# A change to a kernel

A Trainium2 kernel in raw Bass. Each change is traced through the code before it is run; then its result is given, and at the end why.

## The inputs

From the reference program:

~~~python
D_MODEL = 1024
BATCH = 1
SEQ = 256
DEPTH = 2
N_META = 16
BLOCK = 128
N_PAD = BLOCK - N_META
FOX_HEADS = 8
FOX_HEAD_DIM = D_MODEL // 16
FOX_WIDTH = FOX_HEADS * FOX_HEAD_DIM
GLA_HEADS = 4
GLA_WIDTH = D_MODEL // 2
GLA_DV = GLA_WIDTH // GLA_HEADS
GLA_DK = GLA_DV // 2
GLA_KWIDTH = GLA_HEADS * GLA_DK
GLA_GATE_RANK = 16
GLA_GATE_TEMP = 16.0
D_FF = ((8 * D_MODEL // 3 + 127) // 128) * 128
RMS_EPS = 1e-6
SPLIT_SIZES = (FOX_WIDTH, FOX_WIDTH, FOX_WIDTH, FOX_HEADS, GLA_KWIDTH, GLA_KWIDTH, GLA_WIDTH, GLA_GATE_RANK, GLA_WIDTH, D_MODEL, D_MODEL)
N_IN = 3 * FOX_WIDTH + FOX_HEADS + 2 * GLA_KWIDTH + 2 * GLA_WIDTH + GLA_GATE_RANK + 2 * D_MODEL
N_A_LAYERS = DEPTH // 2
N_B_LAYERS = DEPTH - N_A_LAYERS
MEM_TOKENS = 256
D_FF_2 = 2816
HEAD_DIM = 64
MEM_HEADS = 4
MEM_WIDTH = MEM_HEADS * HEAD_DIM
MLSTM_HEADS = 4
MLSTM_HEAD_DIM = 192
MLSTM_WIDTH = MLSTM_HEADS * MLSTM_HEAD_DIM
MLSTM_CHUNK = 128
CONV_WIDTH = 4
HEADS_PER_GROUP = 4
NUM_BUCKETS = 32
def setup_inputs(seed=0):
    out = dict(first_inputs(seed))
    for name, value in second_inputs(seed + 1).items():
        if name != "x":
            out[name + "_2"] = value
    return out
def setup_inputs(seed=0):
    import zlib
    import numpy as np
    out = dict(_drawn_inputs(seed))
    spreads = {}
    factors = {'g_gla_out': 2.799,
     'g_pre_ffn2': 3.656,
     'g_post_ffn2': 5.236,
     'ffn1_norm_2': 8.0,
     'ffn2_norm_2': 8.0,
     'mix_norm_2': 7.617,
     'mem_norm_2': 8.0,
     'mem_q_norm_2': 8.0,
     'mem_k_norm_2': 8.0,
     'a_h_norm_2': 41.966,
     'b_q_norm_2': 42.457,
     'kv_norm_2': 33.094,
     'kv_k_norm_2': 37.492,
     'rel_bias_2': 50.829}
    for name, (base, spread) in spreads.items():
        noise = np.random.default_rng([zlib.crc32(name.encode()), seed]).standard_normal(out[name].shape)
        drawn = base * np.exp(spread * noise) if base else spread * noise
        out[name] = __import__('jax').numpy.asarray(drawn.astype(out[name].dtype))
    for name, factor in factors.items():
        out[name] = (out[name] * factor).astype(out[name].dtype)
    return out
~~~

## The kernel

This version passes the check below. Parts that the changes do not touch are left out, as marked.

~~~python
import math
from contextlib import ExitStack
import numpy as np
import concourse.bass as bass
from concourse import mybir
F32 = mybir.dt.float32
F32R = mybir.dt.float32r
ALU = mybir.AluOpType
ACT = mybir.ActivationFunctionType
AX_X = mybir.AxisListType.X
P = 128
D = 1024
KD = D // P
SEQ = 256
N_META = 16
T1 = N_META + SEQ
# ... lines 17 to 20 left out
NEG = -1e30
RING = 7
# ... lines 23 to 28 stand in the diff
FOX_W = FOX_HEADS * HD
GLA_HEADS, GLA_DK, GLA_DV = 4, 64, 128
# ... lines 31 to 39 left out
DIL_HEADS = 4
# ... lines 41 to 108 left out
B_HEAD = [("bq", 0, s) for s in (0, 2, 4, 1)]
B_ORDER = [("bq", 0, 3), ("bq", 0, 5), ("mkv", 1, 0), ("bq", 0, 6), ("mkv", 1, 1), ("bq", 0, 7), ("mkv", 1, 2), ("mkv", 1, 3)]
B_NORMS = (B_HEAD + B_ORDER)[0:10]
B_GROUPS = [(0, (0, 1, 2)), (12, (3, 4, 5)), (None, (6,)), (24, (7,)), (None, (8,)), (28, (9,))]
B_GROUP_AT, B_GROUP_STEP = (2, 4, 5, 6, 7, 8), (1, 4, 5, 6, 7, 8)
B_UNIT_STEP, B_MEM_STEP, B_TURN_STEP = 3, 10, 10
B_IDLE, B_EARLY = 4, 4
B_ROW_AT = (4, 6, 8)
B_BANK = (0, 2, 3, 6, 1, 4, 5, 7)
# ... lines 118 to 149 left out
    for L in range(DEPTH):
# ... lines 151 to 192 left out
        self.first, self.banks = 0, 2
def weave(main, sides, count):
    count.step = 0
    for _ in main:
        count.step += 1
        for g in sides:
            next(g, None)
    for g in sides:
        for _ in g:
            for o in sides:
                if o is not g:
                    next(o, None)
# ... lines 205 to 217 left out
def program(nc, IN, out):
    ctx = ExitStack()
    sems = {}
    def S(name):
        if name not in sems:
            sems[name] = ctx.enter_context(nc.semaphore(name))
        return sems[name]
    E, A, V, G, Y = nc.tensor, nc.scalar, nc.vector, nc.gpsimd, nc.sync
    plan = weights(IN)
    UNITS = len(plan)
    AT = {key: u for u, (key, *_) in enumerate(plan)}
# ... lines 229 to 246 left out
    stat_a, stat_b, cols_a = fixed.take("stat_a", 8), fixed.take("stat_b", 8), fixed.take("cols_a", 8)
# ... lines 248 to 278 left out
    T = SEQ
# ... lines 280 to 282 left out
    k_sh = keep.take("k_sh", 6, T)
# ... lines 284 to 318 left out
    b_q = mb.take("b_q", 8, T)
    hd = mb.pair("hd", 6, T)
    b_km = mb.take("b_km", 2, T)
    b_vm = mb.take("b_vm", 2, 256)
    SSb = [mb.take(f"ssb{i}", 3 * T) for i in range(2)]
    PPb = [mb.take(f"ppb{i}", 3 * T) for i in range(3)]
    masks = CONST_AT["causal"][0]
    PTb = [mb.take(f"ptb{i}", 3 * T) for i in range(2)] + [cst[:, masks:masks + 3 * T]]
    dgb = [mb.take(f"dgb{i}", P) for i in range(2)]
# ... lines 328 to 341 left out
    bank = [ctx.enter_context(nc.psum_tensor(f"bank{i}", [P, 512], F32)) for i in range(8)]
    def C(name):
        a, w = CONST_AT[name]
        return cst[:, a:a + w]
# ... lines 346 to 357 left out
    def slab(t, u):
        _, _, rows, a, w = plan[u]
        return t[0:rows, u % RING, 0:a * w].rearrange("p (a b) -> p a b", a=a)
    def flat(t, u):
        _, _, rows, a, w = plan[u]
# ... lines 363 to 371 left out
        L, g = (i, 3) if kind == "m" else (i // 2, 1 + 4 * (i % 2))
# ... lines 373 to 396 left out
    MEM_UNITS = [(pair, i, t0, n, 2 * pair + hh, hh) for pair in range(2) for i, (t0, n) in enumerate(TOK_TILES2) for hh in range(2)]
    MEM_N = len(MEM_UNITS)
    B_UNITS_N = 2 * DIL_HEADS
# ... lines 400 to 402 left out
    def query_scale(at, pair, tile, hh):
        c0 = at + 4 * pair + 2 * tile + hh
        return rq[:, c0:c0 + 1]
# ... lines 406 to 414 stand in the diff
        pair, i, hh = n // 4, n // 2 % 2, n % 2
        return pair, i, hh, TOK_TILES2[i][0], TOK_TILES2[i][0] + P
    def mem_pair(m):
        return m // 2, m % 2, TOK_TILES2[m % 2][0]
    def b_raw(n):
        name, _, s = B_NORMS[n]
        return b_q[:, s, :] if name == "bq" else b_km[:, s, :]
    def sync_program():
# ... lines 423 to 427 left out
        for u, (key, pieces, rows, a, w) in enumerate(plan):
# ... lines 429 to 431 left out
            if u >= RING:
                Y.wait_ge(S("used"), u - RING + 1)
# ... lines 434 to 441 left out
    def gpsimd_program():
# ... lines 443 to 466 left out
        for L in range(DEPTH):
            u = AT["d", 2 * L, NF - 1]
            G.wait_ge(S("used"), u + 1)
# ... lines 470 to 479 left out
            ones = C("ones")[0:1, :].unsqueeze(1).broadcast_to([1, FOX_HEADS // 2, T1])
            for odd, r in ((0, 64), (1, 0)):
                for dst, row in ((qa, r + 1), (ka, r)):
                    G.dma_start(dst[row:row + 1, odd::2, :], ones).then_inc(S("aug"), 16)
# ... lines 484 to 489 left out
        G.wait_ge(S("used"), u + 1)
        G.dma_start(ms, IN["mem_2"][0].rearrange("(t p) d -> p t d", p=P)).then_inc(S("mem_in"), 16)
        u = AT["d", 4, NF - 1]
        G.wait_ge(S("used"), u + 1)
# ... lines 494 to 500 left out
        G.wait_ge(S("used"), u + 1)
# ... lines 502 to 509 left out
    def tensor_program():
# ... lines 511 to 518 stand in the diff
            E.wait_ge(lo_ready[u % RING], u // RING + 1)
            for k in K:
                mm(out_, w(k, 1), x(k, 0), False, False)
            for k in K:
                m = mm(out_, w(k, 0), x(k, 1), False, last and k == K[-1])
            return m
        def xin(cols):
            return lambda k, part: (xh, xl)[part][:, k, cols[0]:cols[1]]
        def slab_cols(u, c0, w):
            return lambda k, part: slab((whi, wlo)[part], u)[:, k, c0:c0 + w]
        def stat(cols, b, after=None):
# ... lines 530 to 544 left out
        def head(slabs, x, fill, stat_at=None):
            n = x(0, 0).shape[1]
            def low(k):
                E.wait_ge(S("xlo"), KD * fill + k + 1)
                for b, M, u in slabs:
                    m = mm(bank[b][0:M, 0:n], slab(whi, u)[:, k, 0:M], x(k, 1), False, k == KD - 1)
                    if k == KD - 1:
                        m.then_inc(S("used"), 1)
# ... lines 553 to 573 left out
        def next_bank():
            i = c.proj - c.first
            if c.banks == MIX_FIRST:
                before = [j for j in range(i) if MIX_BANKS[j] == MIX_BANKS[i]]
                if before:
                    E.wait_ge(S("evac"), c.first + before[-1] + 1)
# ... lines 580 to 585 left out
        def project(key, x, M=P):
# ... lines 587 to 589 left out
            products(bank[b][0:M, 0:n], u, slab_cols(u, 0, M), x).then_inc(S("used"), 1)
# ... lines 591 to 633 left out
        def ffn(F):
# ... lines 635 to 645 left out
            for j in range(J, NF):
# ... lines 647 to 673 left out
                if F == 7 and j in RES_AT:
# ... lines 675 to 679 left out
                    for k in range(4):
                        t0, d0 = N_META + q // 2 * P, 4 * (q % 2)
# ... lines 682 to 756 left out
        def mixer1(L):
            x, xq = xin(cols1), xin(out_cols1[L])
            q0, q1 = out_cols1[L]
            def main():
# ... lines 761 to 781 left out
            def gla():
# ... lines 783 to 834 left out
                for h in H:
# ... lines 836 to 849 left out
                    mm(bank[4][:, 0:T1], C("mean128"), (xa, ybuf[:, 5:7, :])[h % 2][:, 1, :], True, True).then_inc(S("go_ms"), 1)
                    yield
            tv0 = c.tv
            def fox():
# ... lines 854 to 857 left out
                for i in range(FOX_N + 3):
                    if i < FOX_N:
                        pair, tl, t0, n, h, hh, W = units[i]
# ... lines 861 to 863 left out
                        mm(bank[2][:, 0:W], qa[:, h, t0:t0 + P], ka[:, h, 0:W], True, True).then_inc(S("fox_s"), 1)
                    if 0 <= i - 2 < FOX_N:
                        pair, tl, t0, n, h, hh, W = units[i - 2]
# ... lines 867 to 875 left out
                    if 0 <= i - 3 < FOX_N:
                        pair, tl, t0, n, h, hh, W = units[i - 3]
# ... lines 878 to 883 left out
                        for st, (s0, ns) in enumerate(key_tiles(W)):
                            m = mm(bank[6][:, t0:t0 + n], fox_v(pair, st)[:, HD * hh:HD * hh + P],
                                   ybuf_pt[(i - 3) % 2][:, st * P:st * P + n], hh == 0 and st == 0, hh == 1 and s0 + ns == W)
                        m.then_inc(S("fox_pv"), 1)
                    yield
            weave(main(), [gla(), fox()], c)
            for s in range(4):
                for name in MIX_OUT[L]:
                    u, o = AT[name, L, s], ofp if name == "fo" else ogp
                    for q in range(2):
# ... lines 894 to 896 left out
                        elif s == q == 0 and name == "fo":
                            E.wait_ge(S("fox_o"), 4 * L + 4)
# ... lines 899 to 908 stand in the diff
                E.wait_ge(S("m_free"), KD * L + 6 + d % 2 + 1)
                products(bank[d][:, 0:out_cols[1] - out_cols[0]], u, slab_cols(u, 0, P), xin(out_cols)).then_inc(S("used"), 1)
        def mixer2a():
            x = xin(cols2)
            xm = lambda k, part: a_mp[part][:, k, :]
            tv0, hn0, out0 = c.tv, c.hn, c.out
            taken = lambda key: c.first + A_TAKEN[key] + 1
            def main():
# ... lines 917 to 928 left out
                for n, k in enumerate(A_CELL_ROWS):
# ... lines 930 to 945 left out
                    for d, u in enumerate(us):
                        m = mm(bank[A_BANK[d]][:, 0:T], slab(whi, u)[:, k, :], cellp[1][:, k, :], False, n == KD - 1)
                        if n == KD - 1:
                            m.then_inc(S("used"), 1)
                    yield
            def turns():
                for n, key in enumerate(A_VALUES):
                    while c.step < A_STEP[key] + 1:
                        yield
                    E.wait_ge(S("evac"), taken(key))
                    if c.tv > 0:
                        E.wait_ge(S("tv_c"), c.tv)
                    turn_values([vz[:, 0, :], vz[:, 1, :]], n % 2, TOK_TILES2, 6)
                    yield
            def norms():
                for n, key in enumerate(A_NORMS):
                    while c.step < A_STEP[key] + 2:
                        yield
                    E.wait_ge(S("hn_sq"), hn0 + n + 1)
                    if n > 1:
                        E.wait_ge(S("hn_rs"), hn0 + n - 1)
                    if c.mub > 0:
                        E.wait_ge(S("a_w"), 2 * c.mub)
                    if key[0] == "aq":
                        for tile in range(2):
                            m = mm(bank[A_NORM_BANK[n]][:, 2 * tile:2 * tile + 2], hsq[:, n % 2, tile * P:tile * P + P], C("mean64")[:, HALVES], True, True)
                    else:
                        m = mm(bank[A_NORM_BANK[n]][:, 0:T], C("mean64"), hsq[:, n % 2, :], True, True)
                        c.out += 1
                    m.then_inc(S("hn_ms"), 1)
                    c.hn += 1
                    yield
            def cells():
                for h in range(ML_HEADS):
# ... lines 980 to 983 left out
                    if h == 0:
                        E.wait_ge(S("a_mu"), 1)
                        E.wait_ge(S("evac"), c.first + 6)
# ... lines 987 to 1029 left out
            def memory():
                for m, step in enumerate(A_MEM_AT):
                    pair, tl, t0 = mem_pair(m)
# ... lines 1033 to 1039 left out
                    for hh in range(2):
                        mm(bank[2][:, hh * T:hh * T + T], a_qm[:, pair, t0:t0 + P], a_km[:, 2 * pair + hh, :], True, True).then_inc(S("mem_s"), 1)
# ... lines 1042 to 1052 left out
                    if tl == 0:
                        E.wait_ge(S("tv_c"), tv0 + 1 + A_VALUES.index(("mkv", 2 + pair)))
# ... lines 1055 to 1062 left out
            xo = lambda k, part: cellp[part][:, k, :]
            for d in range(A_EARLY, KD):
                u = AT["awo", 0, d]
                products(bank[A_BANK[d]][:, 0:T], u, slab_cols(u, 0, P), xo).then_inc(S("used"), 1)
        def shared_kv():
# ... lines 1068 to 1070 left out
            def main():
                head_projects(keys[0:HEAD], x, FILL["kv"])
                yield
                for key in keys[HEAD:]:
                    project(key, x)
                    yield
                yield
            def norms():
                while c.step < 2:
                    yield
                for i in range(6):
                    E.wait_ge(S("hn_sq"), c.hn + 1)
                    E.wait_ge(S("hn_rs"), c.hn - 1)
                    mm(bank[6 + i % 2][:, 0:T], C("mean64"), ksq[:, i, :], True, True).then_inc(S("hn_ms"), 1)
                    c.hn += 1
                    c.out += 1
                    yield
            def turns():
                for i, step in enumerate(KV_TURN):
                    while c.step < step:
                        yield
                    E.wait_ge(S("evac"), c.first + KV_ORDER.index(6 + i) + 1)
                    if c.tv > 0:
                        E.wait_ge(S("tv_c"), c.tv)
                    turn_values(kzb, i % 2, TOK_TILES2, 5)
                    yield
            weave(main(), [norms(), turns()], c)
        def mixer2b():
            x = xin(cols2)
            xm = lambda k, part: b_mp[part][:, k, :]
            xo = lambda k, part: hd[part][:, k, :] if k < 6 else b_hm[part][:, k - 6, :]
            hn0, tv0, out0 = c.hn, c.tv, c.out
            def main():
                head_projects(B_HEAD, x, FILL["b"])
                yield
                for i, key in enumerate(B_ORDER, HEAD):
                    if key[0] == "mkv":
                        E.wait_ge(S("mp_lo"), 2 * KD)
                    if i >= HEAD + 2:
                        E.wait_ge(S("evac"), c.proj - 1)
# ... lines 1111 to 1122 stand in the diff
            def norms():
                for q, (at, members) in enumerate(B_GROUPS):
                    while c.step < B_GROUP_AT[q]:
                        yield
                    E.wait_ge(S("hn_sq"), hn0 + members[-1] + 1)
                    if q == 0:
                        E.wait_ge(S("evac"), c.first + 1)
                    else:
                        E.wait_ge(S("hn_rs"), hn0 + q)
                    if at is None:
                        m = mm(bank[7][:, 0:T], C("mean64"), bsq[:, members[0] % 6, :], True, True)
                    else:
                        for j, n in enumerate(members):
                            for tile in range(2):
                                m = mm(bank[7][:, 4 * j + 2 * tile:4 * j + 2 * tile + 2], bsq[:, n % 6, tile * P:tile * P + P], C("mean64")[:, HALVES], True, True)
                    m.then_inc(S("hn_ms"), 1)
            def turns():
                for s in range(2):
                    while c.step < B_TURN_STEP + s:
                        yield
                    E.wait_ge(S("evac"), c.first + 10 + s + 1)
                    E.wait_ge(S("hn_rs"), hn0 + len(B_GROUPS))
                    E.wait_ge(S("tv_c"), c.tv)
                    turn_values([b_vz[:, 0, :], b_vz[:, 1, :]], s, TOK_TILES2, 7)
            def scores(b):
                pair, i, groups = B_BATCHES[b]
                t0 = TOK_TILES2[i][0]
                W = t0 + P
                E.wait_ge(S("evac"), c.first + (3, 6)[pair])
# ... lines 1152 to 1160 stand in the diff
                for n in range(B_UNITS_N + 3):
                    while c.step < B_UNIT_STEP + n:
# ... lines 1163 to 1168 stand in the diff
                        E.wait_ge(S("b_c"), n - 2)
# ... lines 1170 to 1175 stand in the diff
                                    m = mm(b_outs(g)[half_rows(hh), t0:t0 + P], v_sh[:, k, v:v + HD],
# ... lines 1177 to 1191 stand in the diff
                        yield
                    m, odd = i // 2, i % 2
                    if not odd and m < MEM_PAIRS:
# ... lines 1195 to 1201 stand in the diff
                            R = half_rows(hh)
# ... lines 1203 to 1211 stand in the diff
                                ins = mm(bank[1][:, hh * T + st * P:hh * T + st * P + P], b_pp[(m - 1) % 2][:, hh, st * P:st * P + P], dgm[hh], True, True)
                        ins.then_inc(S("mem_t"), 1)
                    if odd and m > 0:
                        pair, tl, t0 = mem_pair(m - 1)
# ... lines 1216 to 1218 left out
                        elif tl == 0:
                            E.wait_ge(S("mem_o"), 2 + pair)
                        for st in range(2):
                            for hh in range(2):
                                v = (2 * pair + hh) * HD
                                ins = mm(bank[7][half_rows(hh), t0:t0 + P], b_vm[:, st, v:v + HD], b_pt[(m - 1) % 2][:, hh, st * P:st * P + P], st == 0, st == 1)
                                if st == 1:
                                    ins.then_inc(S("mem_pv"), 1)
            weave(main(), [norms(), turns(), dilated(), memory()], c)
            E.wait_ge(S("mem_o"), 4)
# ... lines 1229 to 1235 stand in the diff
        E.wait_ge(S("par0"), 16)
        E.transpose(bank[0][0:P, 0:16], g1[0:16, :], ident[0:16, 0:16]).then_inc(S("gain_t"), 1)
        turn_rows()
        E.wait_ge(S("gains"), 1)
        for L in range(DEPTH):
# ... lines 1241 to 1253 left out
    def scalar_program():
# ... lines 1255 to 1265 left out
        def hi_until(n):
            while c.hi < min(n, UNITS):
                u = c.hi
                A.wait_ge(full[u % RING], full_at[u])
                if u >= RING:
                    A.wait_ge(S("used"), u - RING + 1)
                A.activation(flat(whi, u), flat(wraw, u), ACT.Copy).then_inc(S("hi"), 1)
# ... lines 1273 to 1275 left out
        def squares(src, n, ready, part=range(KD)):
# ... lines 1277 to 1297 left out
        def in_squares(name, cols, part=range(KD)):
            squares(lambda k: hT[:, k, cols[0]:cols[1]], cols[1] - cols[0], lambda k: wait_h(A, H_OF_FILL[name], k), part)
        def fill_high(name, cols, k):
            wait_h(A, H_OF_FILL[name], k)
            dst = b_mp[0][:, k, :] if name == "kv" else xh[:, k, cols[0]:cols[1]]
            A.activation(dst, hT[:, k, cols[0]:cols[1]], ACT.Copy, scale=fill_gain(name)(k)).then_inc(S("xhi"), 1)
# ... lines 1304 to 1406 left out
        def mixer1(L):
            q0, q1 = out_cols1[L]
            def main():
# ... lines 1410 to 1567 left out
        def mixer2a():
# ... lines 1569 to 1587 left out
            def main():
# ... lines 1589 to 1616 left out
            def turns():
                for key in A_VALUES:
                    while c.step < A_STEP[key] + 1:
                        yield
                    name, s = key
                    if name == "av":
                        turned([a_v[:, i, s * P:s * P + P] for i in range(2)], TOK_TILES2, 6)
                    else:
                        turned([a_vm[:, 3 * HD * (2 * i + s - 2):3 * HD * (2 * i + s - 2) + 4 * HD].rearrange("p (b c) -> p b c", c=P)[:, :, 0:HD]
                                for i in range(2)], TOK_TILES2, 6, True)
                    yield
            def norms():
                for n, key in enumerate(A_NORMS):
                    while c.step < A_STEP[key] + 2:
                        yield
                    A.wait_ge(S("hn_ms"), hn0 + n + 1)
                    if key[0] == "aq":
                        rsqrt(rq[:, 24 + 4 * key[1]:28 + 4 * key[1]], bank[A_NORM_BANK[n]][:, 0:4], "hn_rsq")
                    else:
                        rsqrt(hsq[:, n % 2, :], bank[A_NORM_BANK[n]][:, 0:T], "hn_rsq")
                    c.hn += 1
                    yield
# ... lines 1639 to 1646 left out
            def silus():
                for h in range(ML_HEADS):
# ... lines 1649 to 1653 left out
                    R = slice(r0, r0 + n)
# ... lines 1655 to 1690 left out
            def memory():
                for m, step in enumerate(A_MEM_AT):
                    pair, tl, t0 = mem_pair(m)
# ... lines 1694 to 1719 left out
        def shared_kv():
            def square(s):
                A.wait_ge(S("evac"), c.first + KV_ORDER.index(s) + 1)
                A.activation(ksq[:, s, :], kraw[:, s, :], ACT.Square).then_inc(S("hn_sq"), 1)
            def main():
                c.first = c.proj
                in_squares("kv", cols2)
                hi_until(AT["kv", 0, 0] + HEAD + 1)
                stat(cols2, 7)
                for s in range(HEAD):
                    square(s)
                yield
                for i, s in enumerate(KV_ORDER[HEAD:]):
                    ahead(("kv", 0, s))
                    if s < 6:
                        square(s)
                    fill_high("f6", cols2, i)
                    yield
                yield
            def norms():
                while c.step < 2:
                    yield
                for i in range(6):
                    A.wait_ge(S("hn_ms"), c.hn + 1)
                    rsqrt(ksq[:, i, :], bank[6 + i % 2][:, 0:T], "hn_rsq")
                    c.hn += 1
                    yield
            def turns():
                for s, step in enumerate(KV_TURN):
                    while c.step < step:
                        yield
                    turned([v_sh[:, i, s * P:s * P + P] for i in range(2)], TOK_TILES2, 5)
                    yield
# ... lines 1753 to 1756 left out
        def mixer2b():
            hn0 = c.hn
            def square(n):
                A.wait_ge(S("evac"), c.first + n + 1)
                A.activation(bsq[:, n % 6, :], b_raw(n), ACT.Square).then_inc(S("hn_sq"), 1)
            def main():
# ... lines 1763 to 1781 left out
            def norms():
                for q, (at, members) in enumerate(B_GROUPS):
                    while c.step < B_GROUP_STEP[q]:
                        yield
                    A.wait_ge(S("hn_ms"), hn0 + q + 1)
                    if at is None:
                        rsqrt(bsq[:, members[0] % 6, :], bank[7][:, 0:T], "hn_rsq")
                    else:
                        rsqrt(rq[:, at:at + 4 * len(members)], bank[7][:, 0:4 * len(members)], "hn_rsq")
            def turns():
                for s in range(2):
# ... lines 1793 to 1799 stand in the diff
                    for e in B_SCALES[n]:
                        z = e % 2
                        A.wait_ge(S("b_r"), e + 1)
# ... lines 1803 to 1808 stand in the diff
                        if n >= 5:
                            A.wait_ge(S("b_pv"), n - 3 - n % 2)
                        ins = A.activation(pt[:, 0:min(cut, 4 * P)], bank[2][:, 0:min(cut, 4 * P)], ACT.Copy)
# ... lines 1812 to 1818 stand in the diff
                        if e >= 3:
                            A.wait_ge(S("b_t"), e - 2)
# ... lines 1821 to 1834 stand in the diff
                        yield
                    m, odd = i // 2, i % 2
                    stats = (stat_b, cols_a)
                    if odd and m < MEM_PAIRS:
# ... lines 1839 to 1841 left out
                        for hh in range(2):
                            ins = A.activation(dgm[hh], ident, ACT.Copy, scale=stats[m % 2][:, 6 + hh:7 + hh])
                        ins.then_inc(S("mem_d"), 1)
                    if not odd and m > 0:
# ... lines 1846 to 1848 left out
                        A.activation(b_pt[(m - 1) % 2], bank[1].rearrange("p (a t) -> p a t", a=2), ACT.Copy).then_inc(S("mem_c"), 1)
                    if not odd and m < MEM_PAIRS:
                        A.wait_ge(S("mem_nm"), MEM_PAIRS + m + 1)
                        if m == 0:
                            A.wait_ge(S("used"), AT["mkv", 1, 3] + 1)
                        elif m >= 2:
                            A.wait_ge(S("mem_t"), MEM_PAIRS + m - 1)
                        exp_ln()
                        for hh in range(2):
                            pair, tl, t0 = mem_pair(m)
                            A.activation(b_pp[m % 2][:, hh, :], bank[4 + hh][:, 0:T], ACT.Exp, bias=stats[m % 2][:, 2 + hh:3 + hh], scale=query_scale(24, pair, tl, hh),
                                         accum_out=stats[m % 2][:, 4 + hh:5 + hh]).then_inc(S("mem_e"), 1)
                    if odd and m > 0:
                        pair, tl, t0 = mem_pair(m - 1)
                        if tl == 1:
                            A.wait_ge(S("mem_pv"), MEM_N + 2 * m)
                            A.activation(b_hm[0][:, pair, :], bank[7][:, 0:T], ACT.Copy).then_inc(S("mem_oh"), 1)
            def squares_of():
                for i in range(HEAD, len(B_NORMS)):
# ... lines 1868 to 1874 stand in the diff
                if d > 0:
                    fill_high("f7", cols2, d - 1)
# ... lines 1877 to 1888 left out
        for L in range(DEPTH):
# ... lines 1890 to 1899 left out
    def vector_program():
# ... lines 1901 to 1968 left out
        def to_lo(dst, src, hi, ready, n):
            V.wait_ge(S(ready), n)
            return V.tensor_tensor(dst, src, hi.bitcast(F32), ALU.subtract)
# ... lines 1972 to 2088 left out
                        V.tensor_tensor(zb[i % 2][:, 0:w], b[:, 0:w], scaled, ALU.mult).then_inc(S("evac"), 1)
                    else:
                        V.tensor_copy(zb[i % 2][:, 0:w], b[:, 0:w]).then_inc(S("evac"), 1)
                    c.tv += 1
                yield
        def mixer1(L):
            tv0 = c.tv
            q0, q1 = out_cols1[L]
# ... lines 2097 to 2108 left out
                V.tensor_tensor(rst2[0:GATE_RANK, :], b[0:GATE_RANK, 0:T1], rst[0:GATE_RANK, :], ALU.mult).then_inc(S("evac"), 1)
                b = took(("gq", L, 0))
                V.scalar_tensor_tensor(gq[:, 0, :], b[:, 0:T1], GLA_DK ** -0.5, rst, ALU.mult, ALU.mult).then_inc(S("evac"), 1)
                b = took(("gq", L, 1))
                V.scalar_tensor_tensor(gq[:, 1, :], b[:, 0:T1], GLA_DK ** -0.5, rst, ALU.mult, ALU.mult).then_inc(S("evac"), 1)
                for q in range(2):
                    b = took(("gk", L, q))
                    V.tensor_tensor(gk[:, q, :], b[:, 0:T1], rst, ALU.mult).then_inc(S("evac"), 1)
# ... lines 2117 to 2127 left out
                    V.scalar_tensor_tensor(dst[64:128, 2 * s + 1, a0:a1], b[64:128, 0:a1 - a0], scale, rst[64:128, a0:a1], ALU.mult, ALU.mult).then_inc(S("evac"), 1)
# ... lines 2129 to 2141 left out
                        own(V.tensor_tensor_scan(cum, C("ones")[H8, :], cum, 0.0, ALU.mult, ALU.add))
# ... lines 2143 to 2148 left out
                            own(V.tensor_tensor_scan(z, C("ones"), z, 0.0, ALU.mult, ALU.add))
# ... lines 2150 to 2155 left out
                    V.tensor_tensor(gr[:, i, q0:q1], b[:, 0:q1 - q0], rst[:, q0:q1], ALU.mult).then_inc(S("evac"), 1)
# ... lines 2157 to 2162 left out
                    V.tensor_tensor(smh[:, i, q0:q1], b[:, 0:q1 - q0], rst[:, q0:q1], ALU.mult).then_inc(S("evac"), 1)
# ... lines 2164 to 2329 left out
        def mixer2a():
# ... lines 2331 to 2370 left out
                V.tensor_tensor(cf, b[32:36, 0:T], rst[H4, N_META:T1], ALU.mult).then_inc(S("evac"), 1)
# ... lines 2372 to 2412 left out
                own(V.tensor_tensor_scan(cf, C("ones")[H4, 0:T], cf, 0.0, ALU.mult, ALU.add))
# ... lines 2414 to 2417 left out
                own(V.tensor_tensor_scan(mu, C("ones")[H4, 0:T], ci, 0.0, ALU.mult, ALU.max))
# ... lines 2419 to 2439 left out
            def norms():
                for n, key in enumerate(A_NORMS):
# ... lines 2442 to 2448 left out
                    else:
                        rsqrt(hsq[:, n % 2, :], bank[A_NORM_BANK[n]][:, 0:T], "hn_rs")
                        V.wait_ge(S("hn_rs"), hn0 + n + 1)
                        for hh in range(2):
                            R = slice(64 * hh, 64 * hh + 64)
# ... lines 2454 to 2458 left out
            def cells():
                for h in range(ML_HEADS):
# ... lines 2461 to 2489 left out
                    for q, (i, r0, n) in enumerate(A_PIECES[h]):
                        R = slice(r0, r0 + n)
                        ins = V.scalar_tensor_tensor(cell[i][R], bank[3][R, q * T:q * T + T], gain3[R, i:i + 1], tmp[R, 1, :], ALU.mult, ALU.mult)
                    ins.then_inc(S("a_cn"), 1)
            def memory():
                for m, step in enumerate(A_MEM_AT):
                    pair, tl, t0 = mem_pair(m)
# ... lines 2497 to 2529 left out
        def shared_kv():
# ... lines 2531 to 2533 left out
                V.tensor_tensor(kraw[:, s, :], b[:, 0:T], rs, ALU.mult).then_inc(S("evac"), 1)
            def main():
# ... lines 2536 to 2550 left out
                        V.tensor_tensor(kzb[s % 2], b[:, 0:T], rs, ALU.mult).then_inc(S("evac"), 1)
# ... lines 2552 to 2554 left out
            def norms():
                while c.step < 3:
                    yield
                for i in range(6):
                    V.wait_ge(S("hn_rsq"), c.hn + 1)
                    V.wait_ge(S("evac"), c.first + KV_ORDER.index(i) + 1)
                    rsqrt(ksq[:, i, :], bank[6 + i % 2][:, 0:T], "hn_rs")
                    V.wait_ge(S("hn_rs"), c.hn + 1)
                    V.scalar_tensor_tensor(k_sh[:, i, :], kraw[:, i, :], gain2[:, 77:78], ksq[:, i, :], ALU.mult, ALU.mult).then_inc(S("hn_out"), 1)
                    c.hn += 1
                    yield
# ... lines 2566 to 2569 left out
        def mixer2b():
            hn0 = c.hn
            rs = rst[:, N_META:T1]
            def take(i):
                name, _, s = key = (B_HEAD + B_ORDER)[i]
                V.wait_ge(S("used"), AT[key] + 1)
# ... lines 2576 to 2585 left out
            def main():
# ... lines 2587 to 2605 left out
            def norms():
                for q, (at, members) in enumerate(B_GROUPS):
                    while c.step < B_GROUP_STEP[q]:
                        yield
                    V.wait_ge(S("hn_rsq"), hn0 + q + 1)
                    if at is None:
                        n = members[0]
                        rsqrt(bsq[:, n % 6, :], bank[7][:, 0:T], "hn_rs")
                        V.wait_ge(S("hn_rs"), hn0 + q + 1)
                        V.wait_ge(S("evac"), c.first + n + 1)
                        V.scalar_tensor_tensor(b_raw(n), b_raw(n), gain2[:, 75:76], bsq[:, n % 6, :], ALU.mult, ALU.mult).then_inc(S("hn_out"), 1)
                    else:
                        rsqrt(rq[:, at:at + 4 * len(members)], bank[7][:, 0:4 * len(members)], "hn_rs")
                        V.wait_ge(S("hn_rs"), hn0 + q + 1)
            def add_bias(b):
                pair, i, groups = B_BATCHES[b]
                W = TOK_TILES2[i][0] + P
                if b == 0:
                    V.wait_ge(S("bias_in"), 16 * 12)
                V.wait_ge(S("b_s"), 2 * b + 2)
                V.wait_ge(S("hn_rs"), hn0 + pair + 1)
# ... lines 2627 to 2633 stand in the diff
            def greatest(hh, W, added):
                mx, nm = (stat_a[:, 4 * hh + y:4 * hh + y + 1] for y in range(2))
                V.wait_ge(S("b_sb"), added)
# ... lines 2637 to 2668 stand in the diff
                        yield
                    m, odd = i // 2, i % 2
                    stats = (stat_b, cols_a)[m % 2]
                    if odd and m < MEM_PAIRS:
                        V.wait_ge(S("mem_e"), MEM_N + 2 * m + 2)
                        V.reciprocal(stats[:, 6:8], stats[:, 4:6]).then_inc(S("mem_r"), 1)
# ... lines 2675 to 2682 left out
                        V.scalar_tensor_tensor(stats[:, 2:4], stats[:, 0:2], -1.0, rq[:, c0:c0 + 2], ALU.mult, ALU.mult).then_inc(S("mem_nm"), 1)
                    if odd and m > 0:
# ... lines 2685 to 2691 stand in the diff
                    lo_until(AT["g", 7, 0] + HEAD)
                add_out(d, ("bo", 0, d), "f7", B_BANK)
# ... lines 2694 to 2707 left out
        for L in range(DEPTH):
# ... lines 2709 to 2744 left out
~~~

## The check

Each version is built for the chip and then run in the instruction-level simulator with its race detector on. The run must end, and the outputs must be finite and agree with the reference within bounds. A version can fail by a data race, a semaphore race, a deadlock, NaN or inf, wrong values, a read of memory that it has not written, or a refusal by the build. The simulator fills memory that was never written with NaN and refuses most reads of bytes that still belong to an earlier tile.

## Change 1, to the kernel above

~~~diff
--- before.py
+++ after.py
@@ -23,6 +23,7 @@
 SLOT = 1024
 LEAD = 4
 AWAKE = 8
+MIX_AWAKE = (0, 6)
 HEAD = 4
 TAIL = 3
 FOX_HEADS, HD = 8, 64
@@ -406,9 +407,12 @@
     HALVES = slice(63, 65)
     def half_rows(hh):
         return slice(64 * hh, 64 * hh + 64)
-    B_BATCHES = [(0, 0, range(3)), (0, 1, range(2)), (0, 1, range(2, 3)), (1, 0, range(3)), (1, 1, range(2)), (1, 1, range(2, 3))]
-    B_BATCH_STEP = (0, 2, 3, 4, 6, 7)
-    B_SCALES = [(), (0,), (1,), (), (2, 3), (4,), (5,), (), (6, 7), (), ()]
+    B_BATCHES = [(0, 0, range(3)), (0, 1, range(2)), (0, 1, range(2, 3)), (1, 0, range(3)), (1, 1, range(3))]
+    B_BATCH_STEP = (0, 2, 3, 4, 6)
+    B_SCALES = [(), (0,), (1,), (), (2, 3), (4,), (5,), (6,), (7,), (), ()]
+    B_PAIR_DONE = (6, 10)
+    def b_score(hh, j, W):
+        return bank[hh][:, j * W:j * W + W] if j * W < 512 else bank[HEAD + hh][:, 0:W]
     def b_outs(g):
         return (bank[3][:, 0:T], bank[3][:, T:2 * T], bank[6][:, T:2 * T])[g]
     def b_unit(n):
@@ -511,8 +515,7 @@
         c = Count()
         def mm(out_, lhsT, rhs, first, last):
             return E.matmul(out_, lhsT, rhs, start=first, stop=last, skip_group_check=True)
-        def products(out_, u, w, x, n_k=KD, first=True, last=True, k0=0):
-            K = range(k0, k0 + n_k)
+        def products(out_, u, w, x, K=range(KD), first=True, last=True):
             E.wait_ge(S("hi"), u + 1)
             for k in K:
                 mm(out_, w(k, 0), x(k, 0), first and k == K[0], False)
@@ -899,10 +902,12 @@
                         elif s == q == 0:
                             E.wait_ge(S("evac"), c.proj)
                             E.wait_ge(S("go_out"), 4 * L + 4)
-                        m = products(bank[b][:, 0:q1 - q0], u, slab_cols(u, q * P, P), lambda k, part: o[part][:, k, q0:q1], n_k=4)
+                        m = products(bank[b][:, 0:q1 - q0], u, slab_cols(u, q * P, P), lambda k, part: o[part][:, k, q0:q1], range(4))
                         m.then_inc(S("used") if q == 1 else S("m_half"), 1)
             out_cols = out_cols1[L]
             E.wait_ge(S("m_free"), KD * L + 6)
+            for _ in range(MIX_AWAKE[L]):
+                mm(bank[0][:, 0:SEQ], C("mean1024"), C("ones")[:, 0:SEQ], True, True)
             head([(d, P, AT["wo", L, d]) for d in range(HEAD)], xin(out_cols), FILL[f"y{L}"])
             for d in range(HEAD, KD):
                 u = AT["wo", L, d]
@@ -1111,12 +1116,17 @@
                     c.proj += 1
                     products(b_bank(i)[:, 0:T], AT[key], slab_cols(AT[key], 0, P), xm if key[0] == "mkv" else x).then_inc(S("used"), 1)
                     yield
-                for _ in range(B_IDLE):
+                for z in range(B_IDLE):
+                    if z == B_IDLE - 1:
+                        E.wait_ge(S("b_sb"), 2 * len(B_BATCHES))
+                        E.wait_ge(S("b_out"), 3)
+                        u = AT["bo", 0, 0]
+                        products(bank[B_BANK[0]][:, 0:T], u, slab_cols(u, 0, P), xo, (0, 2, 4), last=False)
                     yield
                 E.wait_ge(S("b_out"), 6)
                 for d in range(B_EARLY):
                     u = AT["bo", 0, d]
-                    products(bank[B_BANK[d]][:, 0:T], u, slab_cols(u, 0, P), xo, n_k=6, last=False)
+                    products(bank[B_BANK[d]][:, 0:T], u, slab_cols(u, 0, P), xo, (1, 3, 5) if d == 0 else range(6), first=d > 0, last=False)
                     yield
                 yield
                 yield
@@ -1152,9 +1162,11 @@
                 if b > 0:
                     E.wait_ge(S("b_sb"), 2 * b)
                 for j, g in enumerate(groups):
+                    if j * W >= 512:
+                        E.wait_ge(S("evac"), c.first + 12)
                     for hh in range(2):
                         R = half_rows(hh)
-                        m = mm(bank[hh][:, j * W:j * W + W], b_q[R, 2 * g + pair, t0:t0 + P], k_sh[R, 2 * g + pair, 0:W], True, True)
+                        m = mm(b_score(hh, j, W), b_q[R, 2 * g + pair, t0:t0 + P], k_sh[R, 2 * g + pair, 0:W], True, True)
                         if g == groups[-1]:
                             m.then_inc(S("b_s"), 1)
             def dilated():
@@ -1163,6 +1175,17 @@
                         yield
                     if n in B_BATCH_STEP:
                         scores(B_BATCH_STEP.index(n))
+                    if 0 <= n - 2 < B_UNITS_N:
+                        i = b_unit(n - 2)[1]
+                        E.wait_ge(S("b_d"), n - 1)
+                        if n - 2 > 0:
+                            E.wait_ge(S("b_c"), n - 2)
+                        if n - 2 == 6:
+                            E.wait_ge(S("b_out"), 2)
+                        for q in range(3 * (i + 1)):
+                            o = bank[2][:, q * P:q * P + P] if q < 4 else bank[6][:, (q - 4) * P:(q - 3) * P]
+                            m = mm(o, PPb[(n - 2) % 3][:, q * P:q * P + P], dgb[(n - 2) % 2], True, True)
+                        m.then_inc(S("b_t"), 1)
                     if 0 <= n - 3 < B_UNITS_N and n % 2 == 0:
                         pair, i, _, t0, W = b_unit(n - 3)
                         ns = i + 1
@@ -1170,6 +1193,8 @@
                         if pair == 1 and i == 0:
                             E.wait_ge(S("b_out"), 3)
                         for g in range(3):
+                            if g == 2 and n - 2 in (2, 6):
+                                E.wait_ge(S("b_c"), n - 1)
                             for k in range(ns):
                                 for hh in range(2):
                                     v = (4 * g + 2 * pair + hh) * HD
@@ -1177,15 +1202,6 @@
                                            PTb[(n - 4 + hh) % 3][:, (g * ns + k) * P:(g * ns + k) * P + P], k == 0, k == ns - 1)
                                     if g == 2 and k == ns - 1:
                                         m.then_inc(S("b_pv"), 1)
-                    if 0 <= n - 2 < B_UNITS_N:
-                        i = b_unit(n - 2)[1]
-                        E.wait_ge(S("b_d"), n - 1)
-                        if n - 2 > 0:
-                            E.wait_ge(S("b_c"), n - 2)
-                        for q in range(3 * (i + 1)):
-                            o = bank[2][:, q * P:q * P + P] if q < 4 else bank[6][:, (q - 4) * P:(q - 3) * P]
-                            m = mm(o, PPb[(n - 2) % 3][:, q * P:q * P + P], dgb[(n - 2) % 2], True, True)
-                        m.then_inc(S("b_t"), 1)
             def memory():
                 for i in range(2 * MEM_PAIRS + 2):
                     while c.step < B_MEM_STEP + i:
@@ -1195,7 +1211,7 @@
                         pair, tl, t0 = mem_pair(m)
                         E.wait_ge(S("hn_out"), out0 + 1 + pair)
                         if m == 0:
-                            E.wait_ge(S("evac"), c.first + 12)
+                            E.wait_ge(S("b_sb"), 2 * len(B_BATCHES))
                         else:
                             E.wait_ge(S("mem_e"), MEM_N + 2 * m)
                         for hh in range(2):
@@ -1203,9 +1219,7 @@
                             mm(bank[4 + hh][:, 0:T], b_q[R, 6 + pair, t0:t0 + P], b_km[R, pair, :], True, True).then_inc(S("mem_s"), 1)
                     if not odd and m > 0:
                         E.wait_ge(S("mem_d"), m)
-                        if m == 1:
-                            E.wait_ge(S("b_sb"), 2 * len(B_BATCHES))
-                        else:
+                        if m > 1:
                             E.wait_ge(S("mem_c"), MEM_PAIRS + m - 1)
                         for hh in range(2):
                             for st in range(2):
@@ -1229,7 +1243,7 @@
             for d in range(KD):
                 u = AT["bo", 0, d]
                 if d < B_EARLY:
-                    products(bank[B_BANK[d]][:, 0:T], u, slab_cols(u, 0, P), xo, n_k=2, first=False, k0=6).then_inc(S("used"), 1)
+                    products(bank[B_BANK[d]][:, 0:T], u, slab_cols(u, 0, P), xo, (6, 7), first=False).then_inc(S("used"), 1)
                 else:
                     products(bank[B_BANK[d]][:, 0:T], u, slab_cols(u, 0, P), xo).then_inc(S("used"), 1)
         E.wait_ge(S("in"), 64)
@@ -1793,7 +1807,7 @@
                     while c.step < B_TURN_STEP + s:
                         yield
                     turned([b_vm[:, i, s * P:s * P + P] for i in range(2)], TOK_TILES2, 7)
-            def dilated():
+            def scales():
                 for n in range(B_UNITS_N + 3):
                     while c.step < B_UNIT_STEP + n:
                         yield
@@ -1803,6 +1817,14 @@
                         if e >= 2:
                             A.wait_ge(S("b_t"), e - 1)
                         A.activation(dgb[z], C("flip"), ACT.Copy, scale=stat_a[:, 4 * z + 3:4 * z + 4]).then_inc(S("b_d"), 1)
+            def output(pair, g):
+                if g == 1:
+                    A.wait_ge(S("b_out"), 3 * pair + 1)
+                A.activation(hd[0][:, 2 * g + pair, :], b_outs(g), ACT.Copy).then_inc(S("b_oh"), 1)
+            def dilated():
+                for n in range(B_UNITS_N + 3):
+                    while c.step < B_UNIT_STEP + n:
+                        yield
                     if 0 <= n - 2 < B_UNITS_N:
                         pt, cut = PTb[(n - 2) % 3], 3 * P * (b_unit(n - 2)[1] + 1)
                         A.wait_ge(S("b_t"), n - 1)
@@ -1812,7 +1834,11 @@
                         if cut > 4 * P:
                             ins = A.activation(pt[:, 4 * P:cut], bank[6][:, 0:cut - 4 * P], ACT.Copy)
                         ins.then_inc(S("b_c"), 1)
-                    exps = () if n >= B_UNITS_N or n % 4 == 2 else (n - 1, n) if n % 4 == 3 else (n,)
+                    if n in B_PAIR_DONE:
+                        A.wait_ge(S("b_pv"), n - 2)
+                        for g in (0, 2):
+                            output(B_PAIR_DONE.index(n), g)
+                    exps = () if n >= B_UNITS_N or n == 2 else (2, 3) if n == 3 else (n,)
                     for e in exps:
                         z, W = e % 2, b_unit(e)[4]
                         A.wait_ge(S("b_nm"), e + 1)
@@ -1821,14 +1847,8 @@
                         exp_ln()
                         A.activation(PPb[e % 3][:, 0:3 * W], SSb[z][:, 0:3 * W], ACT.Exp, bias=stat_a[:, 4 * z + 1:4 * z + 2],
                                      accum_out=stat_a[:, 4 * z + 2:4 * z + 3]).then_inc(S("b_e"), 1)
-                    if 0 <= n - 3 < B_UNITS_N:
-                        pair, i, hh = b_unit(n - 3)[0:3]
-                        if i == 1 and hh == 1:
-                            A.wait_ge(S("b_pv"), n - 2)
-                            for g in (0, 2, 1):
-                                if g == 1:
-                                    A.wait_ge(S("b_out"), 3 * pair + 1)
-                                A.activation(hd[0][:, 2 * g + pair, :], b_outs(g), ACT.Copy).then_inc(S("b_oh"), 1)
+                    if n in B_PAIR_DONE:
+                        output(B_PAIR_DONE.index(n), 1)
             def memory():
                 for i in range(2 * MEM_PAIRS + 2):
                     while c.step < B_MEM_STEP + i:
@@ -1868,7 +1888,7 @@
                     while c.step < i - 2:
                         yield
                     square(i)
-            weave(main(), [norms(), squares_of(), turns(), dilated(), memory()], c)
+            weave(main(), [scales(), squares_of(), norms(), turns(), dilated(), memory()], c)
             c.proj += 12
             for d in range(KD):
                 ahead(("bo", 0, d))
@@ -2627,7 +2647,7 @@
                 for hh in range(2):
                     h = 2 * pair + hh
                     for j, g in enumerate(groups):
-                        ins = V.scalar_tensor_tensor(SSb[hh][:, g * W:g * W + W], bank[hh][:, j * W:j * W + W], query_scale(12 * pair, g, i, hh),
+                        ins = V.scalar_tensor_tensor(SSb[hh][:, g * W:g * W + W], b_score(hh, j, W), query_scale(12 * pair, g, i, hh),
                                                      bias[:, 4 * g + h, T - W:T], ALU.mult, ALU.add)
                     ins.then_inc(S("b_sb"), 1)
                     yield hh
@@ -2637,32 +2657,45 @@
                 own(V.reduce_max(mx, SSb[hh][:, 0:3 * W], AX_X))
                 wait_own()
                 V.tensor_scalar(nm, mx, -1.0, None, ALU.mult).then_inc(S("b_nm"), 1)
+            def scales():
+                for n in range(B_UNITS_N + 3):
+                    while c.step < B_UNIT_STEP + n:
+                        yield
+                    for e in B_SCALES[n]:
+                        z = e % 2
+                        V.wait_ge(S("b_e"), e + 1)
+                        V.reciprocal(stat_a[:, 4 * z + 3:4 * z + 4], stat_a[:, 4 * z + 2:4 * z + 3]).then_inc(S("b_r"), 1)
+            def output(pair, j, g):
+                s = 2 * g + pair
+                to_lo(hd[1][:, s, :], b_outs(g), hd[0][:, s, :], "b_oh", 3 * pair + j + 1).then_inc(S("b_out"), 1)
             def dilated():
                 adding = None
                 for n in range(B_UNITS_N + 3):
                     while c.step < B_UNIT_STEP + n:
                         yield
-                    for e in B_SCALES[n]:
-                        z = e % 2
-                        V.wait_ge(S("b_e"), e + 1)
-                        V.reciprocal(stat_a[:, 4 * z + 3:4 * z + 4], stat_a[:, 4 * z + 2:4 * z + 3]).then_inc(S("b_r"), 1)
                     if n in B_BATCH_STEP:
                         b = B_BATCH_STEP.index(n)
                         adding = add_bias(b)
                         if n % 4 == 0:
                             greatest(next(adding), P, 2 * b + 1)
+                        elif n < HEAD:
+                            for hh in adding:
+                                if n == 3:
+                                    greatest(hh, T, 2 * b + hh + 1)
                         else:
-                            for hh in adding:
-                                if n % 4 == 3:
-                                    greatest(hh, T, 2 * b + hh + 1)
+                            greatest(next(adding), T, 2 * b + 1)
+                            next(adding)
+                    elif n == B_UNITS_N - 1:
+                        greatest(1, T, 2 * b + 2)
+                        output(0, 2, 1)
                     elif n < B_UNITS_N:
                         greatest(next(adding), P, 2 * b + 2)
-                    if 0 <= n - 3 < B_UNITS_N:
-                        pair, i, hh = b_unit(n - 3)[0:3]
-                        if i == 1 and hh == 1:
-                            for j, g in enumerate((0, 2, 1)):
-                                s = 2 * g + pair
-                                to_lo(hd[1][:, s, :], b_outs(g), hd[0][:, s, :], "b_oh", 3 * pair + j + 1).then_inc(S("b_out"), 1)
+                    if n in B_PAIR_DONE:
+                        pair = B_PAIR_DONE.index(n)
+                        for j, g in enumerate((0, 2)):
+                            output(pair, j, g)
+                        if pair == 1:
+                            output(1, 2, 1)
             def memory():
                 for i in range(2 * MEM_PAIRS + 2):
                     while c.step < B_MEM_STEP + i:
@@ -2685,7 +2718,7 @@
                         pair, tl, t0 = mem_pair(m - 1)
                         if tl == 1:
                             to_lo(b_hm[1][:, pair, :], bank[7][:, 0:T], b_hm[0][:, pair, :], "mem_oh", 2 + pair + 1).then_inc(S("mem_o"), 1)
-            weave(main(), [norms(), dilated(), memory()], c)
+            weave(main(), [scales(), norms(), dilated(), memory()], c)
             for d in range(KD):
                 ahead(("bo", 0, d))
                 if d == KD - 1:
~~~

### Trace

**Step 1. Hunks in order.**
- `MIX_AWAKE = (0, 6)` is new.
- `B_BATCHES` drops to 5, with `B_BATCH_STEP` (0,2,3,4,6). `B_SCALES` puts e=6 at n=7 and e=7 at n=8. `B_PAIR_DONE` and `b_score` (banks 4/5 when j*W ≥ 512) are new.
- `products` takes a sequence `K`, and callers are converted.
- mixer1 gets six filler matmuls into bank 0 for L=1.
- mixer2b tensor main issues bo 0, k=(0,2,4), in the last idle step. The rest is (1,3,5), then (6,7).
- Tensor `scores` waits `evac` first+12 for j*W ≥ 512.
- Tensor `dilated` moves transposes ahead of PV, with new waits on `b_out` 2 and `b_c`.
- Tensor `memory` changes its waits for m=0 and m=1.
- Scalar and vector split off `scales` and `output`. `exps`, `greatest` and weave order change.

**Step 2. Accumulation in bo 0.** For d=0 the calls have K=(0,2,4) with start at k=0, then (1,3,5) with `first=d > 0` False, then (6,7) with first=False. All eight k are covered and there is one start. Stop comes only in the last call. For d=1..3, `range(6)` starts and (6,7) ends. The sums are complete.

**Step 3. Operands of the early product.** Slots are 2g+pair, so k=0,2,4 are pair 0. `E.wait_ge(S("b_out"), 3)` follows V's `output(0,0,0)`, `output(0,1,2)` and `output(0,2,1)`, each after its `b_oh`. Both halves of `hd` are written. Bank 0 was last read by `add_bias`, and `b_sb` ≥ 2·5 closes that.

**Step 4. Does `b_sb` reach 10, and with what numbers?** V gives n=0:1, n=1:2, n=2:3,4, n=3:5,6, n=4:7, n=5:8, n=6:9 and 10 (`greatest(next(adding)...)`, then `next(adding)`). `b_nm` is n0:1, n1:2, n3:3,4, n4:5, n5:6, n6:7, n7:8. Scalar's exp e waits e+1 at n=e (e=2 at n=3), so each is available.

**Step 5. SSb and stat_a reuse.** `add_bias` has no wait for exps, so does unit 6's write of SSb[0] at n=6 overtake exp 4? V's `scales` at n=5 waited `b_e` 5. SSb[1] needs exp 5, and `scales` at n=6 waits `b_e` 6 before `dilated`, being first in the weave. Earlier, n=2 needs `b_e` 2 (e=1 at n=2), and n=4 needs 3 with 4 waited. Reciprocal 6 overwrites column 3 after `b_e` 7. ScalarE is strict FIFO, and its scale for e=4 (n=5) precedes exp 6 (n=6). Exp 7 overwrites the sum after `b_nm` 8, behind reciprocal 5.

**Step 6. Batch 4 in PSUM.** W=256: j=0,1 fill bank hh, and j=2 goes to bank 4+hh, columns 0:256. Each fits a bank. `b_s` grows by 2 per batch, reaching 10, and V waits 2b+2. Memory scores reuse banks 4/5 at step 10 after `b_sb` 10, which also implies evac 12. The m=1 transposes in bank 1 come later on the same queue, so removing their wait loses nothing.

**Step 7. Can the evac 12 wait at n=6 (step 9) hang?** Tensor main projects i=11 at step 9, before this side. V's main body is left out. If V took i=11 only at step 10, its n=6 wait for `b_s` 10 would block it. `squares_of` expects evac i+1 at step i-2, so V's cadence appears to put i=11 at step 9. The printed lines show no cycle.

**Step 8. Transposes before PV.**
- n=4: `b_d` 3 comes from scalar `scales` (e=2), fed by V's reciprocal and by exps of n=3. Unit 2 writes banks 2 and 6. PV g=2 then writes bank 6 while scalar might read it. `if g == 2 and n - 2 in (2, 6)` waits `b_c` 3, and scalar's n=4 copy needs only `b_t` 3, already issued.
- n=6: unit 4 uses three blocks, bank 2 only. PV's `b_c` ≥ 4 covers unit 3's bank 6 copy. Scalar n=6 waits `b_pv` 3; that PV needs only `b_c` 4, from n=5. No cycle.
- n=8: unit 6 writes bank 6, whose upper half held pair 0, g=2. `b_out` 2 proves V finished, and scalar's read came before it. `b_c` 7 guards PV g=2.
- n=10: no transpose; PV waits `b_c` 8.

Transpose starts clear bank 6's written-bits over the quadrants, but none falls between a PV group's k=0 and k=1.

**Step 9. Outputs.** At n=6, scalar waits `b_pv` 4, the second PV's count. It copies g=0 (bank 3) and g=2 (bank 6), runs exp 6, then g=1 after `b_out` 1. V's bank 3 read is then over, so the two engines do not meet in bank 3. V's bank 6 read starts after `b_oh` 2. V takes g=1 at n=7 with `b_oh` 3. Pair 1's PV waits `b_out` 3 before bank 3. At n=10 the counts are `b_oh` 4, 5, 6 and `b_out` 4, 5, 6, in matching order.

**Step 10. Scalar weave order.** Squares now precede norms. square(6) at step 4 writes bsq[0], read by group 0, whose `hn_ms` scalar awaited at step 1. square(9) at step 7 writes bsq[3], group 1, awaited at step 4. The `evac` values needed come from V main of the same step, ahead of V's sides.

**Step 11. Dgb and PPb reuse.** Scale e waits `b_t` e-1: e=6 at n=7 needs 5 (tensor n=6), e=7 at n=8 needs 6 (tensor n=7). Exp 7 waits `b_t` 5 for PPb[1]. Both are available on time.

**Step 12. Fillers.** They write bank 0 after `m_free` KD+6, the same guard the head's bank 0 matmul stands behind. Both operands are slices of `cst`. `ones` is at least T1=272 wide and is used on all 128 rows by a scan. Head restarts bank 0 with start, so the filler sum disappears.

**Step 13. Can the early product hang on its weights?** It waits `hi` and `lo_ready` for bo 0 at main step 13, ahead of tensor's n=10 PV. V's n=10 waits for that PV through `b_oh`. If V or A converted bo 0 only at step 14, everything would stop. Those main bodies are left out; formerly step 14 was enough. The printed lines cannot settle it, and a lead-ahead scheme is visible (`ahead`, `hi_until(... + HEAD + 1)`).

**Step 14. Weighing.** Every visible buffer and count closes. The riskiest new access is the transpose ahead of PV in bank 6, closed by the `b_c` n-1 and `b_out` 2 waits. The remaining danger is deadlock, from the unseen conversion schedule of bo 0 or the evac 12 timing. The forecast is that the version passes.

Verdict before the run: it passes the check (chance of passing: 82 in 100).

### Result

The version deadlocked.

~~~text
DeadlockException: Deadlock detected!
simulate(): machine quiescent with 24 timeline(s) still parked — deadlock:
  core 0 I-1464: parked on SemWait { wait: SyncWait { sync_type: semaphore, id: 116, ant_name: Some("used"), wait_mode: sem_ge_imm, wait_value: Some(640), wait_reg: None }, receive_overhead_ns: 0 }
  core 0 I-20457: parked on SemWait { wait: SyncWait { sync_type: semaphore, id: 210, ant_name: Some("b_c"), wait_mode: sem_ge_imm, wait_value: Some(7), wait_reg: None }, receive_overhead_ns: 29 }
  core 0 I-26549: parked on SemWait { wait: SyncWait { sync_type: semaphore, id: 211, ant_name: Some("b_pv"), wait_mode: sem_ge_imm, wait_value: Some(5), wait_reg: None }, receive_overhead_ns: 8 }
  core 0 I-32567: parked on SemWait { wait: SyncWait { sync_type: semaphore, id: 188, ant_name: Some("mem_s"), wait_mode: sem_ge_imm, wait_value: Some(12), wait_reg: None }, receive_overhead_ns: 7 }
[cut]
~~~

## Trying a fix

The tensor queue waits for `b_c` 7 and the scalar queue for `b_pv` 5. At n=8 the tensor engine now transposes unit 6 first, then stops before the g=2 products at the new `E.wait_ge(S("b_c"), n - 1)`. ScalarE produces `b_c` 7 by copying unit 6, but first waits for `b_pv` n - 3 - n % 2 = 5, which those g=2 products raise. Step 8 missed this older wait. The other two printed queues follow; the list is cut. The new `b_c` wait sets the cycle off, yet it protects bank 6 and must stay. The copy reuses `PTb[(n - 2) % 3]`, last read for unit n-5, whose product is `b_pv` n-4: 1, 2, 3, 4, 5 for n=5 to 9. The old formula asks one too many at n=6 and n=8. A repair can ask for exactly n-4.

~~~diff
--- before.py
+++ after.py
@@ -1830,5 +1830,5 @@
                         A.wait_ge(S("b_t"), n - 1)
                         if n >= 5:
-                            A.wait_ge(S("b_pv"), n - 3 - n % 2)
+                            A.wait_ge(S("b_pv"), n - 4)
                         ins = A.activation(pt[:, 0:min(cut, 4 * P)], bank[2][:, 0:min(cut, 4 * P)], ACT.Copy)
                         if cut > 4 * P:
~~~

At n=8 the copy needs only `b_pv` 4, raised at tensor n=6, so `b_c` 7 arrives and the g=2 products proceed. At n=6 and n=8 the running products read the other two `PTb` buffers, so the overwrite stays guarded; bank 6 keeps its `b_c` wait. Odd n are unchanged. The remaining risk is the early `bo` product at step 13, whose weight conversion rests on left-out lines, and which this deadlock could have hidden. Passing is likely. Chance of passing: 87 in 100.

The patched version passed the check.

The run confirms that asking for `b_pv` n-4 ends the deadlock, and that the early `bo` product raises no second fault; the patched version was not run on a chip. The patch cures the fault and gives up neither an overlap nor a part of the change. "Step 8 missed this older wait" is too wide: step 8 names it for n=6 and omits it for n=8. The lower count at n=6 was not tested alone.

## Why change 1 failed

The rule is in the code: a wait must be met by an increment that can run without it.

In the earlier kernel the ScalarE wait was harmless, because the PV block came before the transposes and had no `g == 2` wait.

A chip would hang too. These are real semaphore waits, ScalarE's queue is strict FIFO, and the Trainium skill's page "Debugging Trainium Hangs" names unsatisfiable waits as a cause.

The trace in hindsight. For n=8, the other trip named in `n - 2 in (2, 6)`, step 8 wrote only "`b_c` 7 guards PV g=2" and did not ask what the copy behind that count waits for. n=8 does not behave like n=4 or n=6. At n=4, `if n >= 5` skips the `b_pv` wait, and at n=6 the `g == 2` wait is absent. Only n=8 has both, and all these lines are printed.

Step 14's "Every visible buffer and count closes" is therefore false, and its remaining danger pointed elsewhere. The worries of steps 7 and 13 (evac 12, weights of bo 0) are not the cause: the patched version keeps both waits and ends.

To carry over. When a change moves one block ahead of another on an engine and adds a wait on the consumer's semaphore, evaluate that wait and the consumer's own wait back on this engine for every trip where the new condition holds, since an earlier trip may skip one of them.
